# A change to a kernel

A Trainium2 kernel in Tile. Each change is traced through the code before it is run; then its result is given, and at the end why.

## The inputs

From the reference program:

~~~python
D_MODEL = 1024
BATCH = 1
SEQ = 1024
DEPTH = 2
HEAD_DIM = 64
ATTN_HEADS = 8
ATTN_KV_HEADS = 2
ATTN_GROUP = ATTN_HEADS // ATTN_KV_HEADS
WINDOW = 128
ATTN_BLOCK = 128
ROPE_THETA = 10000.0
RET_HEADS = 4
RET_DK = 64
RET_DV = 64
RET_CHUNK = 128
GLA_HEADS = 4
GLA_DK = 32
GLA_DV = 64
GLA_CHUNK = 64
GLA_GATE_RANK = 16
GLA_GATE_NORMALIZER = 16.0
EPS = 1e-6
ATTN_W = ATTN_HEADS * HEAD_DIM
RET_W = RET_HEADS * RET_DV
GLA_W = GLA_HEADS * GLA_DV
D_MIX = ATTN_W + RET_W + GLA_W
IN_SIZES = (
    ATTN_HEADS * HEAD_DIM, ATTN_KV_HEADS * HEAD_DIM, ATTN_KV_HEADS * HEAD_DIM, ATTN_W,
    RET_HEADS * RET_DK, RET_HEADS * RET_DK, RET_HEADS * RET_DV, RET_W,
    GLA_HEADS * GLA_DK, GLA_HEADS * GLA_DK, GLA_HEADS * GLA_DV, GLA_W,
    GLA_GATE_RANK,
)
D_IN = sum(IN_SIZES)
IN_SPLITS = [int(s) for s in np.cumsum(IN_SIZES)[:-1]]
kernel_name = "hymba_style_swa_retention_gla_hybrid"
_drawn_inputs = setup_inputs
def setup_inputs(seed: int = 0) -> dict:
    key = jax.random.key(seed)
    ks = jax.random.split(key, 16)
    f32 = jnp.float32
    x = jax.random.normal(ks[0], (BATCH, SEQ, D_MODEL), f32)
    c = jax.random.normal(ks[1], (BATCH, D_MODEL), f32)
    positions = jnp.broadcast_to(jnp.arange(SEQ, dtype=jnp.int32)[None, :], (BATCH, SEQ))
    w_mod = jax.random.normal(ks[2], (DEPTH, D_MODEL, 3 * D_MODEL), f32) * (0.5 * D_MODEL ** -0.5)
    b_mod = jax.random.normal(ks[3], (DEPTH, 3 * D_MODEL), f32) * 0.01
    pre_norm_gain = 1.0 + 0.02 * jax.random.normal(ks[4], (DEPTH, D_MODEL), f32)
    post_norm_gain = 1.0 + 0.02 * jax.random.normal(ks[5], (DEPTH, D_MODEL), f32)
    w_in = jax.random.normal(ks[6], (DEPTH, D_MODEL, D_IN), f32) * (D_MODEL ** -0.5)
    attn_sinks = 0.5 * jax.random.normal(ks[7], (DEPTH, ATTN_HEADS), f32)
    gla_gate_w = jax.random.normal(ks[8], (DEPTH, GLA_GATE_RANK, GLA_HEADS * GLA_DK), f32) * (GLA_GATE_RANK ** -0.5)
    gla_gate_b = 0.01 * jax.random.normal(ks[9], (DEPTH, GLA_HEADS * GLA_DK), f32)
    gla_norm_gain = 1.0 + 0.02 * jax.random.normal(ks[10], (DEPTH, GLA_DV), f32)
    w_out = jax.random.normal(ks[11], (DEPTH, D_MIX, D_MODEL), f32) * (D_MIX ** -0.5)
    return {"x": x, "c": c, "positions": positions, "w_mod": w_mod, "b_mod": b_mod,
            "pre_norm_gain": pre_norm_gain, "post_norm_gain": post_norm_gain, "w_in": w_in,
            "attn_sinks": attn_sinks, "gla_gate_w": gla_gate_w, "gla_gate_b": gla_gate_b,
            "gla_norm_gain": gla_norm_gain, "w_out": w_out}
def setup_inputs(seed=0):
    import zlib
    import numpy as np
    out = dict(_drawn_inputs(seed))
    spreads = {}
    factors = {'b_mod': 2.88,
     'pre_norm_gain': 3.588,
     'post_norm_gain': 6.445,
     'attn_sinks': 22.73,
     'gla_gate_b': 8.0,
     'gla_norm_gain': 8.0}
    for name, (base, spread) in spreads.items():
        noise = np.random.default_rng([zlib.crc32(name.encode()), seed]).standard_normal(out[name].shape)
        drawn = base * np.exp(spread * noise) if base else spread * noise
        out[name] = __import__('jax').numpy.asarray(drawn.astype(out[name].dtype))
    for name, factor in factors.items():
        out[name] = (out[name] * factor).astype(out[name].dtype)
    return out
~~~

## The kernel

This version passes the check below. Parts that the changes do not touch are left out, as marked.

~~~python
import math
from contextlib import ExitStack
import numpy as np
import concourse.bass as bass
import concourse.tile as tile
from concourse import bass_utils, mybir
from concourse._compat import with_exitstack
F32 = mybir.dt.float32
F32R = mybir.dt.float32r
I32 = mybir.dt.int32
AF = mybir.ActivationFunctionType
ALU = mybir.AluOpType
AX = mybir.AxisListType
P = 128
D = 1024
S = 1024
DEPTH = 2
NT = S // P
NP_ = NT // 2
KT = D // P
# ... lines 21 to 37 left out
SLOT = KT * 512
WIDE = KT * 544
# ... lines 40 to 43 left out
TOK = ((1, 2, 3, 4), (3, 4, 0, 1))
PLACE = []
for _t, _w in zip(TOK, (0, 2)):
    PLACE.append(dict(gg=_w, rg=5, rq=6, rk=_w, rv=5, gqk=6, gv=_w, kv=5, aq0=6, aq1=_w, ag0=5, ag1=_w,
                      o0=_t[0], o1=_t[1], o2=5, o3=6))
LOG_CLAMP = -24.0
def host_constants():
    f = np.float32
    c = {}
    c["ident"] = np.eye(P, dtype=f)
    i = np.arange(P)
    rope = np.power(f(10000.0), -np.arange(0, 64, 2, dtype=f) / f(64))
    ret = f(1.0) / np.power(f(10000.0), np.arange(32, dtype=f) / f(31))
    freq = np.concatenate([rope, ret]).astype(f)
    c["freq"] = np.broadcast_to(freq, (P, 64)).copy()
    c["causal"] = (i[:, None] <= i[None, :]).astype(f)
    c["mask2"] = ((i[:, None] <= i[None, :]) & (i[:, None] // 32 == i[None, :] // 32)).astype(np.int32)
    c["curmask"] = (i[:, None] >= i[None, :]).astype(np.int32)
    gam = 1.0 - 2.0 ** (-5.0 - np.arange(4, dtype=np.float64))
# ... lines 63 to 65 left out
    cdt = np.zeros((P, 2), f)
# ... lines 67 to 69 left out
    c["ones"] = np.ones((P, 4), f)
    r = np.ones((P, 256), f)
    r[:, ::32] = 0.0
    c["rmask"] = r
    c["hmask"] = (i[:, None] // 32 == np.arange(4)[None, :]).astype(f)
    return c
CONSTS = host_constants()
CNAMES = list(CONSTS)
@with_exitstack
# ... lines 79 to 85 stand in the diff
    bp = ctx.enter_context(tc.tile_pool(name="big", bufs=1))
    gp = ctx.enter_context(tc.tile_pool(name="work", bufs=2))
    ps = ctx.enter_context(tc.tile_pool(name="psum", bufs=3, space=bass.MemoryType.PSUM))
    dr = ctx.enter_context(tc.tile_pool(name="dram", bufs=1, space=bass.MemoryType.DRAM))
    uid = [0]
    def nm(s):
        uid[0] += 1
        return f"{s}_{uid[0]}"
    def mod_stage():
        return gp.tile([P, 512], F32, tag="sm8", name=nm("ms"), bufs=BMOD)
    def t2(dt=F32):
        return gp.tile([P, 512], dt, tag="t2", name=nm("t2"), bufs=B2)
    def t1(dt=F32):
        return gp.tile([P, 256], dt, tag="t1", name=nm("t1"), bufs=B1)
    def stage():
        return gp.tile([P, 512], F32, tag="st", name=nm("st"), bufs=BST)
    def small(w, dt=F32):
        return gp.tile([P, w], dt, tag="sm", name=nm("sm"), bufs=BS)
    def scores(name):
        t = gp.tile([P, 528], F32, tag="smx", name=nm(name), bufs=SMB)
        return t[:, 0:516].rearrange("p (h q) -> p h q", h=4)
    def mm():
        return ps.tile([P, 512], F32, tag="mm", name=nm("mm"), bufs=MMB)
    def aux(dt=F32):
        return ps.tile([P, 512], dt, tag="aux", name=nm("aux"), bufs=8 - MMB)
    def f(ap):
        return ap.bitcast(F32)
    arenas = [bp.tile([P, 2 * WIDE + SLOT], F32R, name="arena0")]
    def place(i):
        n, o, w = PLACES[i]
        return arenas[n][:, o:o + 2 * KT * w].rearrange("p (a k n) -> p a k n", a=2, k=KT)
    def both(x, y):
        return bass.AP(x.tensor, x.offset, [x.ap[0], (y.offset - x.offset, 2), (1, 256)])
    def eng(k):
        return G if EN[k] == "G" else V
    def copy(k, dst, src):
        if EN[k] == "A":
            A.activation(dst, src, AF.Copy)
        else:
            V.tensor_copy(dst, src)
    def dma(k, dst, src):
        {"S": nc.sync, "A": A, "P": G}[EN[k]].dma_start(dst, src)
    def h4(ap):
        return ap.rearrange("p (h q) -> p h q", h=4)
    clk = [0.0]
    jobs = []
    flags = {}
    def mult(dst, lhsT, rhs, start, stop, cost=None):
        T.matmul(dst, lhsT, rhs, start=start, stop=stop)
        if cost is not None:
            clk[0] += cost
            return
        n = 1
        for d in rhs.shape[1:]:
            n *= d
        c = n / 2400.0
        if rhs.dtype == F32R:
            c = max(c, 0.107 if lhsT.shape[-1] > 64 else 0.055)
        else:
            c = max(4 * c, 0.21 if n > 2 else 0.03)
        clk[0] += c
    def transp(dst, src, idn):
        T.transpose(dst, src, idn)
        clk[0] += 0.056 if src.dtype == F32R else 0.109
    def lat(key, l):
        return L[key + "@1"] if l and key + "@1" in L else L[key]
    def job(gen):
        jobs.append([clk[0], None, gen])
    def flag(name, lat=0.0):
        flags[name] = clk[0] + lat
    def ready(j):
        need = j[1]
        if need is not None and need not in flags:
# ... lines 159 to 170 left out
    def pump():
        moved = True
        while moved:
            moved = False
            for j in list(jobs):
                r = ready(j)
                if r is not None and r <= clk[0]:
                    step(j)
                    moved = True
                    break
    def await_flag(name):
        while name not in flags or flags[name] > clk[0]:
# ... lines 183 to 197 left out
    ident = cload("ident", eng=A)
    ones = cload("ones", eng=A)
    allones = ones[:, 0:1].to_broadcast((P, P))
    pos_i = gp.tile([8, P], I32, tag="t1", name="posi", bufs=B1)
    A.dma_start(pos_i, pos_in.rearrange("o (t p) -> (o t) p", p=P))
    freq = cload("freq", eng=A)
    c_act = cp.tile([P, 8], F32, name="c_act")
    th0 = small(8)
    A.activation(th0, c_nat, AF.Tanh, scale=0.5)
# ... lines 207 to 211 left out
    mixS = dr.tile([NT, P, 2, KT, P], F32, name="mixS")
    mixF = dr.tile([NT, P, KT, P], F32, name="mixF")
    aoS = dr.tile([NT, P, 4, P], F32, name="aoS")
    sgS = dr.tile([NT, P, 256], F32, name="sgS")
    srS = dr.tile([NT, P, 256], F32, name="srS")
# ... lines 217 to 219 left out
    modc = {}
    modg = {}
    def mod_rows(l, j, eng=nc.sync):
        rows = t1()[0:16, 0:P]
        eng.dma_start(rows[0:8, :], b_mod[l:l + 1, j * D:(j + 1) * D].rearrange("o (k p) -> (o k) p", p=P))
        eng.dma_start(rows[8:16, :], pre_g[l:l + 1, :].rearrange("o (k p) -> (o k) p", p=P))
        return rows
    def mod_rows_t(rows, pool=aux):
        pr = pool()
        transp(pr[:, 0:16], rows, ident[0:16, 0:16])
        rc = small(16)
        V.tensor_copy(rc, pr[:, 0:16])
        return rc
    def mod_cols(l, j, hh, pm, rc):
        res = modc[(l, j)]
        ks = slice(4 * hh, 4 * hh + 4)
        if j == 0:
            V.tensor_tensor(res[:, ks], pm[:, 0:4], rc[:, ks], ALU.add)
        else:
            col = small(4)
            V.tensor_tensor(col, pm[:, 0:4], rc[:, ks], ALU.add)
# ... lines 241 to 291 stand in the diff
            rows = mod_rows(l, j)
            yield lat("mod1", l)
            rc = mod_rows_t(rows)
        else:
            res = cp.tile([P, D], F32, name=nm("modg"), tag="modg")
            modg[l] = res
        for hh in range(2):
            c0 = j * D + 512 * hh
            acc = gp.tile([P, 512], F32, tag="acc", name=nm("acc"), bufs=1)
            if j == 2:
                G.memset(acc, 0.0)
                nc.sync.dma_start(acc[0:1, :], b_mod[l:l + 1, c0:c0 + 512])
            for k in range(KT):
                wt = mod_stage()
                dma("lwm", wt, w_mod[l, j, hh, :, k, :])
                if k == 0 and j < 2:
                    V.tensor_scalar(acc, wt, c_act[:, k:k + 1], None, ALU.mult)
                else:
                    V.scalar_tensor_tensor(acc, wt, c_act[:, k:k + 1], acc, ALU.mult, ALU.add)
                yield lat("mod2", l)
            yield lat("mod3", l)
            pm = aux()
            if j < 2:
                for b in range(4):
                    mult(pm[:, b:b + 1], acc[:, b * P:(b + 1) * P], ones[:, 0:1], True, True)
                mod_cols(l, j, hh, pm, rc)
                if j == 0:
                    flag(("modh", l, hh), lat("mod4", l))
            else:
                mult(pm, allones, acc, True, True)
                gain = mod_stage()
                nc.sync.dma_start(gain, post_g[l:l + 1, 512 * hh:512 * hh + 512].to_broadcast((P, 512)))
                V.tensor_tensor(res[:, 512 * hh:512 * hh + 512], pm, gain, ALU.mult)
            yield lat("mod5", l)
        flag(("mod", l, j), lat("mod6", l))
    def mod_all(l, js, after=None):
        if after is not None:
            yield (0.0, after)
        for j in js:
            yield from mod_third(l, j)
    sincos = cp.tile([P, NT, 2, 64], F32, name="sincos")
    TWO_PI = 2.0 * math.pi
    def cw_consts(scale):
        rest = TWO_PI
        cs = []
        for _ in range(4):
# ... lines 338 to 340 left out
            cs.append(v)
            rest -= v
        return [v * scale for v in cs]
    MAGIC = 1.5 * 2.0 ** 23
    posr = gp.tile([8, P], F32, tag="t1", name="posr", bufs=B1)
    V.tensor_copy(posr, pos_i)
    pposf = aux()
    transp(pposf[:, 0:8], posr, ident[0:8, 0:8])
    posf = small(8)
    V.tensor_copy(posf, pposf[:, 0:8])
    def tables():
# ... lines 352 to 360 stand in the diff
        V.tensor_scalar(nn, nn, MAGIC, None, ALU.subtract)
        yield
        for cv in cw_consts(4096.0):
            V.scalar_tensor_tensor(ang, nn, -cv, ang, ALU.mult, ALU.add)
            yield
        V.tensor_scalar(n2, ang, 1.0 / TWO_PI, MAGIC, ALU.mult, ALU.add)
        yield
        V.tensor_scalar(n2, n2, MAGIC, None, ALU.subtract)
        yield
        for i, cv in enumerate(cw_consts(1.0)):
            V.scalar_tensor_tensor(red, n2, -cv, red if i else ang, ALU.mult, ALU.add)
            yield
        V.tensor_scalar(red, red, PIF, -PIF, ALU.min, ALU.max)
        yield
        rv = red.rearrange("p (t k) -> p t k", t=NT)
        sn, cs = sincos[:, :, 0, :], sincos[:, :, 1, :]
        A.activation(cs, rv, AF.Sin, scale=0.5)
        A.activation(sn, rv, AF.Sin)
        V.scalar_tensor_tensor(cs, cs, -2.0, cs, ALU.mult, ALU.mult)
        yield
        V.tensor_scalar(cs, cs, 1.0, None, ALU.add)
    def tables_T():
        tbs = []
        for i in range(2):
            yield L["tt1"] if i == 0 else L["tt2"]
            pt = aux()
            for t in range(4):
                transp(pt[:, t * P:(t + 1) * P], sincos[:, 4 * i + t].rearrange("p s k -> p (s k)"), ident)
            tb = t2()
            A.activation(tb, pt, AF.Copy, scale=0.125)
            ts = slice(512 * i, 512 * i + 512)
            nc.sync.dma_start(tabS[:, :, :, ts].rearrange("s c k n -> (s c k) n"), tb)
            tbs.append(tb)
        yield L["tt3"]
        for b in range(4):
            nc.sync.dma_start(tab[32 * b:32 * b + 32], tabS[:, 1].rearrange("s k n -> k s n"))
        flag("tab", L["tt6"])
        for i in range(2):
            for h in range(4):
                yield L["tt4"]
                for j in range(2):
                    nc.sync.dma_start(tabA[h, :, j, 512 * i:512 * i + 512], tbs[i][64 * j:64 * j + 32])
    gnc = cp.tile([P, DEPTH], F32, name="gnc")
# ... lines 404 to 406 left out
    def convert():
        conv, st = flying.pop(0)
        conv(*st)
    def loader(l):
        while queue or flying:
            if queue:
                n, issue, conv = queue.pop(0)
                while flying and sum(len(s) for _, s in flying) + n > LAG + 1:
                    convert()
                flying.append((conv, issue()))
                yield lat("ld1", l)
            else:
                convert()
                yield lat("ld2", l)
        loading[0] = False
    loading = [False]
    def drain():
        while queue:
            n, issue, conv = queue.pop(0)
            while flying and sum(len(s) for _, s in flying) + n > LAG + 1:
                convert()
            flying.append((conv, issue()))
        while flying:
            convert()
    def request(l, n, issue, conv):
        queue.append((n, issue, conv))
        if not loading[0]:
            loading[0] = True
            job(loader(l))
# ... lines 436 to 441 stand in the diff
        src = w_out[l] if name[0] == "o" else w_in[l]
        wt = unit(l, name)
        sv = src[ORDER[name]]
        def issue(kc):
            st = stage().rearrange("p (k n) -> p k n", k=2)
            dma("lw", st, sv[:, 2 * kc:2 * kc + 2, :])
            return (st,)
        def conv(kc, st):
            hi, lo = (wt[:, a, 2 * kc:2 * kc + 2, 0:256] for a in range(2))
            if name[0] == "o" and kc == 3:
                A.activation(hi, st, AF.Copy, scale=gnc[:, l:l + 1])
                V.scalar_tensor_tensor(lo, st, gnc[:, l:l + 1], f(hi), ALU.mult, ALU.subtract)
            else:
                if first == 0:
                    A.activation(hi, st, AF.Copy)
                elif first == 1:
                    V.tensor_copy(hi, st)
                else:
                    copy(f"whi{kc}", hi, st)
# ... lines 461 to 478 stand in the diff
        return arenas[n][:, o:o + KT * 512].rearrange("p (a k n) -> p a k n", a=2, k=4)
    def sw_load(k, i, j):
        st = stage()
        dma("lw", st, w_last[j, 4 * i + k])
        return st
    def sw_split(name, k, st, key):
        w = sw(name)
        copy("sh" + key, w[:, 0, k], st)
        eng("sl" + key).tensor_tensor(w[:, 1, k], st, f(w[:, 0, k]), ALU.subtract)
    def sw_diff(dst, i, k, x, y):
        if i and k > 1:
            V.scalar_tensor_tensor(dst, x, gnc[:, DEPTH - 1:DEPTH], y, ALU.mult, ALU.subtract)
        else:
            eng("sd").tensor_tensor(dst, x, y, ALU.subtract)
    def sw_first(name):
        def conv(k, x, y=None):
            if y is not None:
                sw_diff(x, 0, k, x, y)
            if name[0] == "W" and name[1] == "1" and k > 1:
                w, g = sw(name), gnc[:, DEPTH - 1:DEPTH]
                A.activation(w[:, 0, k], x, AF.Copy, scale=g)
                V.scalar_tensor_tensor(w[:, 1, k], x, g, f(w[:, 0, k]), ALU.mult, ALU.subtract)
            else:
                sw_split(name, k, x, f"w{k}")
            if k == 3:
                flag(("sw", name))
        for k in range(4):
            if name == "T1":
                request(DEPTH - 1, 2, lambda k=k: (sw_load(k, 0, 1), sw_load(k, 0, 0)), lambda *s, k=k: conv(k, *s))
# ... lines 508 to 525 left out
    def accum(dst, lhs_of, rhs_of, ks=range(KT)):
        q = 0
        for a, b in PASSES:
            for k in ks:
                mult(dst, lhs_of(a, k), rhs_of(b, k), q == 0 and ks[0] == 0, q == 3 * len(ks) - 1 and ks[-1] == KT - 1)
                q += 1
                if q % (CHUNK if len(dst.shape) == 2 else CHUNK // 2 + 1) == 0:
                    pump()
    def project(dst, l, t, w, n=256, ks=range(KT)):
        if ks[-1] == KT - 1:
            await_flag(("hT", l, t))
        c = slice((t % 2) * P, (t % 2) * P + P)
        h = hT[(l, t // 2)]
        accum(dst, lambda a, k: h[:, a, k, c], lambda b, k: w[:, b, k, 0:n], ks)
    def project_T(pm, l, hf, w, c):
        h0, h1 = hT[(l, 2 * hf)], hT[(l, 2 * hf + 1)]
        accum(pm.rearrange("p (s n) -> p s n", s=2), lambda a, k: w[:, a, k, c:c + P],
              lambda b, k: both(h0[:, b, k, :], h1[:, b, k, :]))
    def project_P(pm, l, p, w, c):
        h = hT[(l, p)]
        accum(pm, lambda a, k: w[:, a, k, c:c + P], lambda b, k: h[:, b, k, 0:256])
    def rstd_of(ss, w, scale, eps):
        r = small(w)
        if isinstance(eps, float):
            V.tensor_scalar(r, ss, scale, eps, ALU.mult, ALU.add)
        else:
            V.scalar_tensor_tensor(r, ss, scale, eps, ALU.mult, ALU.add)
        G.tensor_tensor(r, r, mhalf[:, :w], ALU.pow)
        return r
    def rstd2(ss):
        sst = small(1)
# ... lines 557 to 667 stand in the diff
    rmask = cload("rmask")
    hmask = cload("hmask")
    reps = cload("reps")
    vdec = cload("vdec")
# ... lines 672 to 679 stand in the diff
        gat.append(gp.tile([P, NT * P], F32R, tag="kT1", name=nm("gaT"), bufs=1)[:, 0:512])
        G.memset(f(gat[-1]), 1.0)
# ... lines 682 to 685 left out
    def gla_tiles():
        for b in range(2):
            z_ = mix_tile(F32).rearrange("p a k q -> p (a k q)")
# ... lines 689 to 696 left out
    sinkn = small(16)
    nc.sync.dma_start(sinkn, sinks.rearrange("(o a) b -> o (a b)", o=1).to_broadcast((P, 16)))
    for l in range(DEPTH):
# ... lines 700 to 702 left out
    gwf = t1()
    G.memset(gwf, 0.0)
    for l in range(DEPTH):
        c = slice(P * l, P * l + P)
# ... lines 707 to 725 left out
    def new_kv():
        kv.clear()
        kv["kT"] = [gp.tile([P, NT * P], F32R, tag=f"kT{a}", name=nm("kT"), bufs=1) for a in range(2)]
# ... lines 729 to 771 left out
        for hf in range(2):
# ... lines 773 to 803 left out
        mx = small(4)
        V.tensor_reduce(mx, sm, AX.X, ALU.max, negate=True)
# ... lines 806 to 862 left out
    def silu2(pg):
        th = t1()
        A.activation(th, pg, AF.Tanh, scale=0.5)
        sg = t1()
        V.scalar_tensor_tensor(sg, th, 1.0, pg, ALU.add, ALU.mult)
        return sg
    def gla_logits(l, t, pg, pa):
        ga = small(16)
        A.activation(ga, pa, AF.Copy)
        g3 = gp.tile([P, 3, 16], F32R, tag="ga", name=nm("ga"), bufs=6)
        G.tensor_copy(g3[:, 0:3:2], ga.unsqueeze(1).to_broadcast((P, 2, 16)))
        G.tensor_tensor(g3[:, 1], ga, f(g3[:, 0]), ALU.subtract)
        dma("ssg", sgS[t], silu2(pg))
        yield lat("gz1", l)
        if t >= 4:
            yield (0.0, ("z", l, 0))
        pt = aux()
        transp(pt[0:48, 0:P], f(g3).rearrange("p a n -> p (a n)"), ident)
        A.activation(gat[l][0:48, (t % 4) * P:(t % 4 + 1) * P], pt[0:48, 0:P], AF.Copy)
        flag(("ga", l, t), lat("gz2", l))
    las = {}
    def gla_log(l, i):
        for t in range(4 * i, 4 * i + 4):
            yield (0.0, ("ga", l, t))
        z = aux()
        mult(z, gwt[:, l, :], gat[l], True, True)
        flag(("z", l, i))
        e, la = t2(), t2()
        A.activation(e, z, AF.Abs)
        V.tensor_scalar(la, z, 0.0, None, ALU.min)
        A.activation(e, e, AF.Exp, scale=-1.0)
        A.activation(e, e, AF.Ln, bias=1.0)
        V.tensor_tensor(la, la, e, ALU.subtract)
        V.tensor_scalar(la, la, 1.0 / 16.0, None, ALU.mult)
        las[(l, i)] = la
        flag(("la", l, i), lat("gl1", l))
# ... lines 899 to 925 left out
        g = gp.tile([P, 2, 25], F32, tag="gs", name=nm("gs"), bufs=2)
# ... lines 927 to 940 left out
    def gla_core(l, p, qk, vs):
# ... lines 942 to 949 left out
        q1, k1 = a1[:, 0:256], a1[:, 256:512]
# ... lines 951 to 1013 left out
        pm = mm()
# ... lines 1015 to 1029 left out
            rqT[0] = gp.tile([P, NT * P], F32, tag=f"kT{p // 2}", name=nm("rq"), bufs=1)
# ... lines 1031 to 1039 left out
    def ret_core(l, t, q, k, v):
# ... lines 1041 to 1082 left out
        sg = t1()
# ... lines 1084 to 1086 left out
        pm = mm()
# ... lines 1088 to 1090 left out
        A.activation(yg, pm, AF.Square, accum_out=ss[:, nh:nh + 1])
# ... lines 1092 to 1117 left out
    def finish(l, t, ss, yg, r=None):
        r = rstd2(ss) if r is None else r
        xt = [t2(), t2()]
        for j in range(2):
            sl = slice(512 * j, 512 * j + 512)
            dma("lx", xt[j], x_in[0, t * P:(t + 1) * P, sl] if l == 0 else xs[t, :, sl])
            V.scalar_tensor_tensor(xt[j], yg[j], r, xt[j], ALU.mult, ALU.add)
            dma("sx", out[0, t * P:(t + 1) * P, sl] if l == DEPTH - 1 else xs[t, :, sl], xt[j])
        yield lat("fin1", l)
        if l + 1 < DEPTH:
            yield from pre(l + 1, t, xt)
# ... lines 1129 to 1152 left out
    class Pair:
# ... lines 1154 to 1176 left out
            hl = [gp.tile([P, 512], F32R, tag="st", name=nm("a22"), bufs=BST).rearrange("p (k q) -> p k q", k=4)
                  for _ in range(2)]
# ... lines 1179 to 1181 left out
        def early(self):
# ... lines 1183 to 1185 left out
        def late(self):
# ... lines 1187 to 1194 left out
    def last_output(l, load_mix):
# ... lines 1196 to 1203 left out
        def summed(yg, bank, s, ss, nh, c=slice(0, 512)):
# ... lines 1205 to 1245 left out
        for p in range(PLAIN // 2, NP_):
# ... lines 1247 to 1275 left out
            if nxt:
                job(finish(l, e, ss[e][:, 0:2], yg[e]))
                pump()
            pm = mm()
# ... lines 1280 to 1282 left out
            if nxt:
                nxt.late()
                pump()
                pm = mm()
                prod(pm, a22, "T4")
                summed(yg[o][0], pm, s1, ss[o][:, 0:1], 0)
                job(finish(l, o, ss[o][:, 0:2], yg[o]))
                pump()
                continue
            pump()
            re = rstd2(ss[e][:, 0:2])
            h0, h1 = slice(0, 256), slice(256, 512)
            y, s = yg[o][0], ss[o]
            pm = mm()
# ... lines 1297 to 1299 left out
            pm = mm()
            prod(pm[:, h1], a22, "T4", c=h1)
            add(y[:, h1], pm[:, h1], s1[:, h1])
            A.activation(stage()[:, h1], y[:, h1], AF.Square, accum_out=s[:, 2:3])
            r = rstd2(s[:, 0:3:2])
            V.tensor_tensor(y[:, h1], y[:, h1], gcol[0][:, h1], ALU.mult)
# ... lines 1306 to 1322 stand in the diff
                pg = mm()
                if name == "gg":
                    project(pg[:, 0:272], l, t, w, 272)
                    job(gla_logits(l, t, pg[:, 0:256], pg[:, 256:272]))
                else:
                    project(pg[:, 0:256], l, t, w)
                    dma("ssr", srS[t], silu2(pg[:, 0:256]))
                pump()
            if p == NP_ - 1:
# ... lines 1332 to 1345 stand in the diff
        for p in range(NP_):
            job(gla_decays(l, p))
        G.memset(stR, 0.0)
        await_flag("tab")
        for p in range(NP_):
            last = p == NP_ - 1
            q = ret_q(l, p, used(l, "rq"))
            pump()
            if last:
                load(l, "gqk")
            ks = {}
            for name in ("rk", "rv"):
                w = used(l, name)
                for tt in range(2):
                    t = 2 * p + tt
                    pm = mm()
                    project(pm[:, 0:256], l, t, w)
                    src = pm[:, 0:256]
                    if name == "rv":
                        v = t1()
                        V.tensor_tensor(h4(v), h4(src), vdec.unsqueeze(2).to_broadcast((P, 4, 64)), ALU.mult)
                        job(ret_core(l, t, q, ks[tt], v))
                    else:
                        ks[tt] = ret_k(t, src)
                    pump()
                if last:
                    load(l, {"rk": "gv", "rv": "kv"}[name])
# ... lines 1373 to 1422 left out
        mx = {}
        def rows(d, hf, *i):
            return d[(slice(4 * hf, 4 * hf + 4), slice(None)) + i].rearrange("t p q -> p t q")
        def gate(g, hf, kk, pm):
# ... lines 1427 to 1439 left out
            ts = slice(0, 4)
            if l == DEPTH - 1:
# ... lines 1442 to 1444 left out
                ts = slice(0, min(t0 + 1, 4)) if t0 else slice(0, 4, 2)
# ... lines 1446 to 1451 left out
        for hf in range(2):
# ... lines 1453 to 1460 left out
        for hf in range(2):
# ... lines 1462 to 1472 left out
            if not hf:
# ... lines 1474 to 1476 left out
                else:
                    load(l, "o0")
                    load(l, "o1")
        if l == DEPTH - 1:
            last_output(l, load_mix)
            return
        mx[0] = load_mix(l, 0)
        await_flag(("mod", l, 2))
        for t in range(NT - 2):
            mx[t + 1] = load_mix(l, t + 1)
            ss = small(2)
            yg = [t2(), t2()]
            for nh in range(2):
                y_half(l, t, nh, mx[t], ss, yg[nh])
            job(finish(l, t, ss, yg))
            pump()
        hold = {}
        for t in range(NT - 2, NT):
            if t + 1 < NT:
                mx[t + 1] = load_mix(l, t + 1)
            hold[t] = (mx[t], small(2), [t2(), t2()])
            y_half(l, t, 0, hold[t][0], hold[t][1], hold[t][2][0])
        load(l + 1, "gg")
        for t in range(NT - 2, NT):
            r = None
            if t == NT - 1:
                r = y_last(l, hold[t][0], hold[t][1], hold[t][2][1])
            else:
                y_half(l, t, 1, hold[t][0], hold[t][1], hold[t][2][1])
            job(finish(l, t, hold[t][1], hold[t][2], r))
# ... lines 1507 to 1512 stand in the diff
        clk[0] = max(clk[0], min(r for r in map(ready, jobs) if r is not None))
        pump()
B2, B1, BS, BST, MMB, SMB, BMOD = 10, 8, 11, 5, 3, 3, 3
EN = {"shw0": "V", "shw1": "A", "shw2": "A", "shw3": "A", "slw0": "V", "slw1": "G", "slw2": "V", "slw3": "G", "sht2": "A", "sht3": "A", "sht4": "A", "slt2": "V", "slt3": "G", "slt4": "G", "sd": "V", "mh0": "A", "mh1": "A", "mh2": "A", "mh3": "A", "mf": "A", "ms0": "V", "ms1": "V", "ms2": "V", "ms3": "V", "yg0": "V", "yg1": "V", "ml0": "V", "ml1": "V", "ml2": "V", "ml3": "V", "mod0": "A", "mod1": "V", "qst": "S", "smh": "A", "sml": "S", "sm0": "S", "sm1": "S", "lao": "S", "sao": "S", "lmix": "S", "ssg": "S", "lsg": "S", "ssr": "S", "lsr": "S", "lx": "S", "sx": "A", "lw": "S", "lwm": "S", "whi0": "V", "whi1": "A", "whi2": "A", "whi3": "A", "wlo0": "V", "wlo1": "V", "wlo2": "V", "wlo3": "G", "xn0": "V", "xn1": "V", "hlo0": "V", "hlo1": "V", "rot0": "V", "rot1": "V", "rdec": "V", "kslo": "V", "qslo": "V", "vlo": "G", "kT": "A", "qT": "A", "sprev": "A", "pn": "G", "pf0": "A", "aoc": "A", "hng": "V", "mh": "A", "gso": "V", "mg": "V", "mgl": "V", "rT": "A", "rv": "A", "gv": "A", "gk": "A", "ak0": "V", "ak1": "V", "ak2": "V", "ak3": "V", "kd0": "G", "kd1": "G", "kd2": "G", "kx1": "G", "kx2": "G", "kx3": "V", "kx4": "V", "qb": "G", "stx": "V"}
L = {"tt6": 3.0, "sw1": 0.45, "ld1": 1.34, "ld2": 1.2, "ld1@1": 1.35, "ld2@1": 1.31, "swW00": 0.0, "swT1": 0.0, "swW11": 0.34, "swW10": 0.4, "tt1": 7.12, "tt2": 1.62, "tt3": 0.84, "tt4": 1.15, "tb1": 12.59, "tb2": 0.89, "rq1": 6.5, "pf3": 11.64, "pf1": 6.18, "pf2": 5.11, "mod1": 4.6, "mod2": 3.86, "mod3": 12.15, "mod4": 6.79, "mod5": 3.18, "mod6": 9.21, "pre1": 7.44, "kv1": 3.56, "kv2": 5.4, "aq1": 6.0, "aq7": 6.12, "ag1": 6.23, "aq2": 2.4, "aq6": 5.2, "aq3": 10.48, "aq4": 7.36, "aq5": 4.92, "hn1": 8.56, "hn2": 2.85, "gz1": 10.94, "gz2": 9.73, "gl1": 2.76, "gd3": 16.72, "gc1": 0.81, "gc2": 1.64, "gc3": 1.94, "gc4": 1.17, "gc6": 1.32, "gc5": 1.06, "rc1": 0.8, "rc2": 2.64, "rc3": 5.87, "rc4": 4.72, "fin1": 6.58, "lay1": 1.0, "gc4@1": 1.09, "mod2@1": 4.0, "mod3@1": 15.1, "mod5@1": 3.36, "mod6@1": 4.11, "pre1@1": 7.83, "kv1@1": 3.37, "kv2@1": 5.28, "aq1@1": 4.66, "aq7@1": 5.28, "ag1@1": 7.05, "aq2@1": 0.82, "aq6@1": 6.35, "aq3@1": 11.11, "aq4@1": 5.23, "aq5@1": 5.22, "hn1@1": 7.81, "hn2@1": 2.85, "gz1@1": 13.93, "gz2@1": 10.64, "gl1@1": 4.6, "gd3@1": 15.9, "gc1@1": 0.31, "gc2@1": 1.94, "gc3@1": 1.33, "gc6@1": 0.86, "gc5@1": 0.94, "rc1@1": 0.0, "rc2@1": 0.87, "rc3@1": 2.72, "rc4@1": 2.98, "fin1@1": 4.28, "lay1@1": 1.54}
CHUNK = 7
LAG = 2
# ... lines 1520 to 1526 stand in the diff
    arrays, ins, cst = {}, {}, {}
    heads = np.arange(512).reshape(2, 4, 64).transpose(1, 0, 2).reshape(-1)
    icols, orows = np.arange(D_IN), np.arange(D)
    icols[AG:AG + 512], orows[0:512] = AG + heads, heads
    icols[AQ:AQ + 512] = AQ + np.arange(512).reshape(2, 2, 2, 2, 32).transpose(1, 3, 0, 2, 4).reshape(-1)
    inputs = dict(inputs)
    w_in = np.asarray(inputs["w_in"])[:, :, icols]
    w_out = np.asarray(inputs["w_out"])[:, orows, :]
    def blocks(a, starts, n):
        return np.stack([a[:, :, c:c + n].reshape(-1, KT, P, n).transpose(0, 2, 1, 3) for c in starts], 1)
    inputs["w_in"] = blocks(w_in, [c for _, c in UNITS[:NIN]], 256)
# ... lines 1538 to 1543 stand in the diff
        arrays[f"in_{name}_dram"] = a
        ins[name] = nc.dram_tensor(f"in_{name}_dram", a.shape, mybir.dt.from_np(a.dtype), kind="ExternalInput").ap()
    for name in CNAMES:
        a = np.ascontiguousarray(CONSTS[name])
        arrays[f"cst_{name}_dram"] = a
        cst[name] = nc.dram_tensor(f"cst_{name}_dram", a.shape, mybir.dt.from_np(a.dtype), kind="ExternalInput").ap()
    out = nc.dram_tensor("out_0_dram", (1, S, D), F32, kind="ExternalOutput").ap()
    with tile.TileContext(nc) as tc:
        with tc.manual_schedule(engines={mybir.EngineType.PE}):
            trunk(tc, ins, cst, out)
    r = bass_utils.run_bass_kernel_spmd(nc, [arrays], core_ids=[0])
    return r.results[0]["out_0_dram"]
~~~

## The check

Each version is built for the chip and then run in the instruction-level simulator with its race detector on. The run must end, and the outputs must be finite and agree with the reference within bounds. A version can fail by a data race, a semaphore race, a deadlock, NaN or inf, wrong values, a read of memory that it has not written, or a refusal by the build. The simulator fills memory that was never written with NaN and refuses most reads of bytes that still belong to an earlier tile. Tile gives a tile its slot at its first write; tiles of one tag take their slots in the order in which the code first writes them, while other ready work may be reordered; a deadlock over slots is found when the kernel is built. The race detector takes semaphore waits and drains, with what follows from them, as order. Queue order serves between TensorE's matmuls and transposes, except in the row-tile case below; on another engine it does not order a compute instruction's write after an earlier compute instruction's read, whatever the distance. It also counts as data races, when nothing orders them, two engines on one PSUM bank and 32-partition quadrant, reads included; two matmuls from different row tiles of one tiling mode into one bank and quadrant; and two Pool instructions in which different Q7 cores both read or both write the same 16 partitions, the cores being counted from each operand's start partition. A wait on an engine's compute instruction covers its earlier compute instructions. Most reads of SBUF or PSUM bytes last written under another tensor's name are refused, padding included.

## Change 1, to the kernel above

~~~diff
--- before.py
+++ after.py
@@ -79,7 +79,7 @@
 def trunk(ctx: ExitStack, tc: tile.TileContext, ins, cst, out):
     nc = tc.nc
     V, A, G, T = nc.vector, nc.scalar, nc.gpsimd, nc.tensor
-    x_in, c_in, pos_in, w_mod, b_mod, pre_g, post_g, w_in, sinks, gw_in, gb_in, gn_in, w_out, w_ga, w_last = [
+    x_in, c_in, pos_in, w_mod, b_mod, pre_g, post_g, w_in, sinks, gw_in, gb_in, gn_in, w_out, w_ga, w_last, w_m0 = [
         ins[n] for n in _INS
     ]
     cp = ctx.enter_context(tc.tile_pool(name="const", bufs=1))
@@ -241,51 +241,6 @@
             V.scalar_tensor_tensor(res[:, ks], col, 1.0, rc[:, 8 + 4 * hh:12 + 4 * hh], ALU.add, ALU.mult)
     def mod_tile(l, j):
         modc[(l, j)] = cp.tile([P, KT], F32, name=nm(f"mod{j}"), tag=f"mod{j}")
-    def mod_first(rws, between):
-        for j in range(2):
-            mod_tile(0, j)
-        rc = []
-        shift, gain = modc[(0, 0)], modc[(0, 1)]
-        def finish(hh, row, acc):
-            pc = mm()
-            for b in range(4):
-                mult(pc[:, 4 + b:5 + b], acc[:, b * P:(b + 1) * P], ones[:, 0:1], True, True)
-            for b in range(4):
-                mult(pc[:, b:b + 1], row[0:1, b * P:(b + 1) * P], ones[0:1, 0:1], True, True)
-            ks = slice(4 * hh, 4 * hh + 4)
-            col = small(4)
-            V.tensor_tensor(col, pc[:, 4:8], rc[1][:, ks], ALU.add)
-            V.scalar_tensor_tensor(gain[:, ks], col, 1.0, rc[1][:, 8 + 4 * hh:12 + 4 * hh], ALU.add, ALU.mult)
-            V.tensor_tensor(shift[:, ks], pc[:, 0:4], rc[0][:, ks], ALU.add)
-            flag(("modh", 0, hh), 0.0)
-        late = None
-        for hh in range(2):
-            wm = [wp.tile([P, KT, 512], F32, name=nm("wm")) for _ in range(2)]
-            acc = t2()
-            row = gp.tile([1, 512], F32, tag="acc", name=nm("row"), bufs=1)
-            pm = mm()
-            for k0, k1 in ((0, 2), (2, 4), (4, 6), (6, 7), (7, 8)):
-                for j in range(2):
-                    nc.sync.dma_start(wm[j][:, k0:k1, :], w_mod[0, j, hh, :, k0:k1, :])
-            between(hh, -1)
-            for k in range(KT):
-                if k == 0:
-                    V.tensor_scalar(acc, wm[1][:, k], c_act[:, k:k + 1], None, ALU.mult)
-                else:
-                    mark[2] = V.scalar_tensor_tensor(acc, wm[1][:, k], c_act[:, k:k + 1], acc, ALU.mult, ALU.add)
-                mult(pm[0:1, :], c_act[:, k:k + 1], wm[0][:, k], k == 0, k == KT - 1)
-                if hh == 0 and k == 3:
-                    rc.extend(mod_rows_t(r_) for r_ in rws)
-                if late is not None and k == FIN:
-                    pump()
-                    finish(0, *late)
-                    pump()
-                between(hh, k)
-            A.activation(row, pm[0:1, :], AF.Copy)
-            if hh == 0:
-                late = (row, acc)
-        finish(1, row, acc)
-        pump()
     def mod_third(l, j):
         if j < 2:
             mod_tile(l, j)
@@ -352,9 +307,8 @@
         PIF = float(np.nextafter(np.float32(math.pi), np.float32(0)))
         tmp = mix_tile(F32).rearrange("p a k q -> p (a k q)").rearrange("p (i n) -> p i n", i=4)
         ang, nn, n2, red = (tmp[:, i] for i in range(4))
-        with tc.issue_after(mark[3].ins):
-            V.tensor_tensor(ang.rearrange("p (t k) -> p t k", t=NT), posf.unsqueeze(2).to_broadcast((P, NT, 64)),
-                            freq.unsqueeze(1).to_broadcast((P, NT, 64)), ALU.mult)
+        V.tensor_tensor(ang.rearrange("p (t k) -> p t k", t=NT), posf.unsqueeze(2).to_broadcast((P, NT, 64)),
+                        freq.unsqueeze(1).to_broadcast((P, NT, 64)), ALU.mult)
         yield
         V.tensor_scalar(nn, ang, 1.0 / (TWO_PI * 4096.0), MAGIC, ALU.mult, ALU.add)
         yield
@@ -436,6 +390,13 @@
     def used(l, name):
         await_flag(("w", l, name))
         return unit(l, name)
+    def low_gate(l, wt, eng_):
+        gt = wt[:, :, :, 256:272]
+        st = t1()
+        sg = st[:, 0:128].rearrange("p (k n) -> p k n", k=KT)
+        eng_.dma_start(sg, w_ga[l])
+        A.activation(gt[:, 0], sg, AF.Copy)
+        V.tensor_tensor(gt[:, 1], sg, f(gt[:, 0]), ALU.subtract)
     def load(l, name, first=None):
         if l >= DEPTH:
             return
@@ -461,18 +422,13 @@
                 e = G if first == 0 or name[0] == "o" and kc == 2 else eng(f"wlo{kc}")
                 e.tensor_tensor(lo, st, f(hi), ALU.subtract)
             if kc == 3:
-                if name == "gg":
-                    gt = wt[:, :, :, 256:272]
-                    st = t1()
-                    sg = st[:, 0:128].rearrange("p (k n) -> p k n", k=KT)
-                    nc.sync.dma_start(sg, w_ga[l])
-                    A.activation(gt[:, 0], sg, AF.Copy)
-                    V.tensor_tensor(gt[:, 1], sg, f(gt[:, 0]), ALU.subtract)
+                if name == "gg" and first is None:
+                    low_gate(l, wt, nc.sync)
                 flag(("w", l, name))
+        if first is not None:
+            return [lambda kc=kc: conv(kc, *issue(kc)) for kc in range(KT // 2)]
         for kc in range(KT // 2):
-            if first is not None:
-                conv(kc, *issue(kc))
-            else:
+            if True:
                 request(l, 1, lambda kc=kc: issue(kc), lambda st, kc=kc: conv(kc, st))
     def sw(name):
         n, o, _ = PLACES[SW[name]]
@@ -557,111 +513,143 @@
         V.tensor_tensor(sst, ss[:, 0:1], ss[:, 1:2], ALU.add)
         return rstd_of(sst, 1, 1.0 / D, EPS)
     hT = {}
-    mark = [None] * 4
-    eb = []
     def squares(xt, to):
         ss = small(2)
         for j in range(2):
             A.activation(to[j], xt[j], AF.Square, accum_out=ss[:, j:j + 1])
         return ss
-    def pre(l, t, xt, early=False, soon=False):
+    def pre(l, t, xt, xn=None):
         p, tt = divmod(t, 2)
         if tt == 0:
             hT[(l, p)] = place(TOK[l][p])
         h = hT[(l, p)]
-        xn = [t2(), t2()]
-        r = rstd2(squares(xt, xn))
+        junk = [t2(), t2()]
+        r = rstd2(squares(xt, junk))
+        xn = xn or junk
         for j in range(2):
             if EN[f"xn{j}"] == "A":
                 A.activation(xn[j], xt[j], AF.Copy, scale=r)
             else:
                 V.tensor_scalar(xn[j], xt[j], r, None, ALU.mult)
-        yield 0.5 if early else L["pf1"] if soon else lat("pre1", l)
-        at = {}
-        def turn(kt, bank, i):
-            at[kt] = bank[:, i * P:(i + 1) * P]
-            transp(at[kt], xn[kt // 4][:, kt % 4 * P:(kt % 4 + 1) * P], ident)
-        if early:
-            if not eb:
-                eb.extend((aux(), aux()))
-            x = aux()
-            for kt in range(KT):
-                turn(kt, x if kt < 4 else eb[kt // 6], kt if kt < 4 else 2 * t + kt % 2)
-        late = []
+        yield lat("pre1", l)
         for j in range(2):
             yield (0.0, ("modh", l, j))
-            if late:
-                with tc.issue_after(mark[2].ins):
-                    V.tensor_tensor(*late.pop(), ALU.subtract)
-            if not early:
-                x = aux()
-                for k in range(4):
-                    turn(4 * j + k, x, k)
+            x = aux()
+            at = [x[:, i * P:(i + 1) * P] for i in range(4)]
+            for k in range(4):
+                transp(at[k], xn[j][:, k * P:(k + 1) * P], ident)
             hf = t2()
             for k in range(4):
                 kt = 4 * j + k
                 ks = slice(k * P, (k + 1) * P)
                 gain, shift = modc[(l, 1)][:, kt:kt + 1], modc[(l, 0)][:, kt:kt + 1]
-                if kt < 6 if early else EN[f"mod{j}"] == "A":
-                    A.activation(hf[:, ks], at[kt], AF.Identity, scale=gain, bias=shift)
+                if EN[f"mod{j}"] == "A":
+                    A.activation(hf[:, ks], at[k], AF.Identity, scale=gain, bias=shift)
                 else:
-                    mark[3] = V.tensor_scalar(hf[:, ks], at[kt], gain, shift, ALU.mult, ALU.add)
+                    V.tensor_scalar(hf[:, ks], at[k], gain, shift, ALU.mult, ALU.add)
             hv = hf.rearrange("p (k n) -> p k n", k=4)
             hi = h[:, 0, 4 * j:4 * j + 4, tt * P:(tt + 1) * P]
             lo = h[:, 1, 4 * j:4 * j + 4, tt * P:(tt + 1) * P]
-            mark[0] = A.activation(hi, hv, AF.Copy)
-            if early and j == 0:
-                late.append((lo, hv, f(hi)))
-            else:
-                i = (V if early else eng(f"hlo{j}")).tensor_tensor(lo, hv, f(hi), ALU.subtract)
-                if early:
-                    mark[1] = i
+            A.activation(hi, hv, AF.Copy)
+            eng(f"hlo{j}").tensor_tensor(lo, hv, f(hi), ALU.subtract)
         flag(("hT", l, t), 3.0)
     def load_x(t, xt, eng_):
         for j in range(2):
             eng_.dma_start(xt[j], x_in[0, t * P:(t + 1) * P, 512 * j:512 * j + 512])
-    def pre_first(t):
-        xt = [t2(), t2()]
-        load_x(t, xt, nc.sync)
+    def pre_first(t, xt):
         yield L["pf3"] + L["pf2"] * (t - 4)
-        yield from pre(0, t, xt)
+        yield from pre(0, t, xt, xt)
     def mix_tile(dt=F32R):
         return gp.tile([P, 2, KT, P], dt, tag="mx", name=nm("mx"), bufs=2)
-    rws = [mod_rows(0, 0, A), mod_rows(0, 1, A)]
-    xe = {}
-    for t in range(2):
-        xk = gp.tile([P, D], F32, tag=f"kT{t}", name=nm("xk"), bufs=1)
-        xe[t] = [xk[:, 512 * j:512 * j + 512] for j in range(2)]
-        load_x(t, xe[t], A)
-    xm = mix_tile(F32).rearrange("p a k q -> p (a k q)")
-    for t in (2, 3):
-        xe[t] = [xm[:, 1024 * (t - 2) + 512 * j:1024 * (t - 2) + 512 * j + 512] for j in range(2)]
-    def between(hh, k):
-        if hh == 0 and k == -1:
-            load(0, "gg", 0)
-        elif hh == 0 and k == 3:
-            for t in range(2):
-                job(pre(0, t, xe[t], True))
-            pump()
-        elif hh == 0 and k == 5:
-            clk[0] += 0.6
-            pump()
-        elif hh == 1 and k == -1:
-            for t in (2, 3):
-                load_x(t, xe[t], nc.sync)
-    with tc.tile_pool(name="first", bufs=1) as wp:
-        mod_first(rws, between)
-    ap = ctx.enter_context(tc.tile_pool(name="big1", bufs=1))
-    arenas.append(ap.tile([P, 4 * SLOT], F32R, name="arena1"))
-    with tc.issue_after(mark[0].ins), tc.issue_after(mark[3].ins):
-        for t in (2, 3):
-            job(pre(0, t, xe[t], soon=True))
+    def x_pair():
+        xm = mix_tile(F32).rearrange("p a k q -> p (a k q)")
+        return [[xm[:, 1024 * i + 512 * j:1024 * i + 512 * j + 512] for j in range(2)] for i in range(2)]
+    def first_stage():
+        for j in range(2):
+            mod_tile(0, j)
+        shift, gain = modc[(0, 0)], modc[(0, 1)]
+        rws = [mod_rows(0, j, A) for j in range(2)]
+        low_gate(0, place(PLACE[0]["gg"]), A)
+        xk = [gp.tile([P, D], F32, tag=f"kT{t}", name=nm("xk"), bufs=1) for t in range(2)]
+        xe = [[x[:, 512 * j:512 * j + 512] for j in range(2)] for x in xk] + x_pair()
+        for t in range(4):
+            load_x(t, xe[t], A if t < 2 else nc.sync)
+        wm = bp.tile([P, 4 * SLOT], F32, tag="arena1", name="wm").rearrange("p (b k n) -> p b k n", b=KT, k=KT)
+        gg = load(0, "gg", 0)
+        sin = tables()
+        rc = [mod_rows_t(r_) for r_ in rws]
+        base = small(8)
+        V.tensor_scalar(base, rc[1][:, 0:8], 1.0, None, ALU.add)
+        sel = small(1)
+        V.tensor_reduce(sel, ident[:, 0:97:32], AX.X, ALU.add)
+        for t in range(4):
+            r = rstd2(squares(xe[t], [t2(), t2()]))
+            for j in range(2):
+                V.tensor_scalar(xe[t][j], xe[t][j], r, None, ALU.mult)
+        acc = [aux() for _ in range(4)]
+        pm = aux()
+        w = place(PLACE[0]["gg"])
+        for p in range(2):
+            hT[(0, p)] = place(TOK[0][p])
+        def products(b, ts):
+            for t in ts:
+                h = hT[(0, t // 2)]
+                c = slice((t % 2) * P, (t % 2) * P + P)
+                for i, (x, y) in enumerate(((0, 0), (0, 1), (1, 0))):
+                    mult(acc[t][:, 0:272], h[:, x, b, c], w[:, y, b, 0:272], b == 0 and i == 0, b == KT - 1 and i == 2)
+        for b in range(KT):
+            wb = wm[:, b]
+            for i in range(2):
+                nc.sync.dma_start(wb[:, 4 * i:4 * i + 4], w_m0[b, :, 4 * i:4 * i + 4].rearrange("p k j n -> p k (j n)"))
+            if b in (0, 2, 4, 5):
+                gg.pop(0)()
+            at = mm()
+            for t in range(4):
+                transp(at[:, t * P:(t + 1) * P], xe[t][b // 4][:, b % 4 * P:b % 4 * P + P], ident)
+            for k in range(KT):
+                g = k % 4
+                mult(pm[32 * g:32 * g + 32, 0:256], c_act[:, k:k + 1].to_broadcast((P, 32)), wb[:, k], k < 4, k > 3, 0.11)
+            row = t1()
+            A.activation(row, pm[:, 0:256], AF.Copy)
+            if b:
+                products(b - 1, (0, 1))
+            c0 = 256 + 2 * b
+            for j in range(2):
+                mult(pm[:, c0 + j:c0 + j + 1], row[:, j * P:(j + 1) * P], sel, True, True)
+            V.scalar_tensor_tensor(gain[:, b:b + 1], pm[:, c0 + 1:c0 + 2], base[:, b:b + 1], rc[1][:, 8 + b:9 + b],
+                                   ALU.add, ALU.mult)
+            V.tensor_tensor(shift[:, b:b + 1], pm[:, c0:c0 + 1], rc[0][:, b:b + 1], ALU.add)
+            hf = t2()
+            A.activation(hf, at, AF.Identity, scale=gain[:, b:b + 1], bias=shift[:, b:b + 1])
+            hv = hf.rearrange("p (s n) -> p s n", s=2)
+            hi, lo = (both(hT[(0, 0)][:, a, b, 0:256], hT[(0, 1)][:, a, b, 0:256]) for a in range(2))
+            A.activation(hi, hv, AF.Copy)
+            V.tensor_tensor(lo, hv, f(hi), ALU.subtract)
+            if b:
+                products(b - 1, (2, 3))
+            for _ in range(3):
+                next(sin, None)
+        for _ in sin:
+            pass
+        arenas.append(bp.tile([P, 4 * SLOT], F32R, tag="arena1", name="arena1"))
+        rg = load(0, "rg", 1)
+        rg.pop(0)()
+        products(KT - 1, range(4))
+        while rg:
+            rg.pop(0)()
+        for j in range(2):
+            flag(("modh", 0, j))
+        flag("tables", 2.0)
+        for t in range(4):
+            flag(("hT", 0, t))
+            job(gla_logits(0, t, acc[t][:, 0:256], acc[t][:, 256:272]))
+        job(gla_log(0, 0))
+        job(tables_T())
+    def late_x():
+        for t, xt in zip(range(4, NT), x_pair() + x_pair()):
+            load_x(t, xt, nc.sync)
+            job(pre_first(t, xt))
         pump()
-    with tc.issue_after(mark[0].ins), tc.issue_after(mark[1].ins):
-        load(0, "rg", 1)
-    for t in range(4, NT):
-        job(pre_first(t))
-    pump()
     causal = cload("causal")
     mask2 = cload("mask2", I32)
     curmask = cload("curmask", I32)
@@ -672,8 +660,7 @@
     cdt = cload("cdt")
     for r in range(2):
         nc.sync.dma_start(gnc[64 * r:64 * r + 64], gn_in.rearrange("l k -> k l"))
-    with tc.issue_after(mark[3].ins):
-        V.tensor_scalar(gnc, gnc, 0.5, None, ALU.mult)
+    V.tensor_scalar(gnc, gnc, 0.5, None, ALU.mult)
     kv = {}
     gat = []
     def new_ga():
@@ -1306,17 +1293,9 @@
             job(finish(l, e, None, yg[e], re))
             job(finish(l, o, None, yg[o], r))
             pump()
-    def table_job():
-        yield L["tb1"]
-        for _ in tables():
-            yield L["tb2"]
-        flag("tables", 2.0)
-        yield from tables_T()
-    gates_done = [0] * DEPTH
     def layer(l):
-        if l == 0:
-            job(table_job())
-        new_ga()
+        if l:
+            new_ga()
         def do_gates(name, p):
             w = used(l, name)
             for t in (2 * p, 2 * p + 1):
@@ -1332,14 +1311,16 @@
                 load(l, "rk" if name == "gg" else "rv")
             if name == "gg" and p % 2:
                 job(gla_log(l, p // 2))
-        for n in ((1, 1, 1, 1), (3, 1))[l]:
-            p0 = gates_done[l]
-            for name in ("gg", "rg"):
-                for p in range(p0, p0 + n):
-                    do_gates(name, p)
-            if l == 0 and p0 == 0:
-                load(l, "rq")
-            gates_done[l] += n
+        if l == 0:
+            for name, p in (("rg", 0), ("rg", 1), ("gg", 2), ("rg", 2), ("gg", 3), ("rg", 3)):
+                do_gates(name, p)
+                if name == "rg" and p == 0:
+                    load(l, "rq")
+        else:
+            for ps_ in ((0, 1, 2), (3,)):
+                for name in ("gg", "rg"):
+                    for p in ps_:
+                        do_gates(name, p)
         job(mod_all(l, (2,)))
         if l + 1 < DEPTH:
             job(mod_all(l + 1, (1, 0), ("mod", l, 2)))
@@ -1507,6 +1488,9 @@
             pump()
         load(l + 1, "rg")
         load(l + 1, "rq")
+    first_stage()
+    new_ga()
+    late_x()
     for l in range(DEPTH):
         layer(l)
     while jobs:
@@ -1520,7 +1504,7 @@
 VDB = 8
 FIN = 1
 _INS = ["x", "c", "positions", "w_mod", "b_mod", "pre_norm_gain", "post_norm_gain", "w_in", "attn_sinks",
-        "gla_gate_w", "gla_gate_b", "gla_norm_gain", "w_out", "w_ga", "w_last"]
+        "gla_gate_w", "gla_gate_b", "gla_norm_gain", "w_out", "w_ga", "w_last", "w_m0"]
 def kernel(**inputs):
     import concourse.bacc as _bacc
     nc = _bacc.Bacc("TRN2", target_bir_lowering=False, num_devices=1, dynamic_dma_scratch_size=1024)
@@ -1538,6 +1522,7 @@
     inputs["w_ga"] = blocks(w_in, [GA], 16)[:, 0]
     inputs["w_out"] = blocks(w_out, [c for _, c in UNITS[NIN:]], 256)[:DEPTH - 1]
     inputs["w_last"] = w_out[DEPTH - 1].reshape(KT, P, 2, 512).transpose(2, 0, 1, 3)
+    inputs["w_m0"] = np.asarray(inputs["w_mod"])[0, :, :2 * D].reshape(P, KT, 2, KT, P).transpose(3, 0, 1, 2, 4)
     inputs["w_mod"] = np.asarray(inputs["w_mod"]).reshape(DEPTH, P, KT, 3, 2, 512).transpose(0, 3, 4, 1, 2, 5)
     for name in _INS:
         a = np.ascontiguousarray(inputs[name])
~~~

### Trace

1. The hunks in order.
 - `trunk` and `_INS` gain `w_m0`. Both lists have 16 names.
 - `mod_first` goes, with its `wm`, `row` and `acc` tiles.
 - `tables` loses an `issue_after`.
 - `low_gate` is split out of `load`, and `load(..., first)` now returns four closures.
 - `pre` loses `early` and `soon` and gains `xn`.
 - `first_stage` is new. It uses tags kT0, kT1, mx, arena1, mod0, mod1, sm, st, t1 and t2, plus five `aux` banks and `mm` banks.
 - `late_x` is new and takes two mx tiles. Pools `first` and `big1` go, and arena1 moves into `bp`.
 - `table_job` and `gates_done` go. Layer 0 runs a fixed gate list, and `new_ga` is called before `late_x`.
 - The host builds `w_m0`.

2. Host layout. `w_mod[0, :, :2D]` reshaped to (128, 8, 2, 8, 128) reads row = 8p+k and column = 1024j+128b+n. The transpose gives [b, p, k, j, n]. The product 128*8*2*8*128 = 2097152 equals 1024*2048. The old `w_mod` reshape also splits rows as (P, KT), so `c_act[:, k]` matches the same rows. `wm` holds 16384 words, so n = 16384/64 = 256 = (j n). Each DMA moves [128, 4, 256] on both sides. Closed.

3. Does the modulation product come out right? For k=0..3, `start` is true on quadrant g=k. For k=4..7 it is false on quadrant k-4. The Trainium skill's PSUM page says `first_mm` clears bits per bank over the written quadrants only. k=1..3 therefore cannot clear quadrant 0, and k=4 adds onto k=0. Each quadrant holds 32 equal copies of its partial sum. `sel` sums `ident[:, 0:97:32]`, columns 0, 32, 64, 96, so it is 1 on those four partitions. `row[:, jP:(j+1)P]` as lhsT against `sel` adds one copy per quadrant: the full sum for 128 columns. All of k=0..7 is covered.

4. Can the column writes in the same bank spoil it? `pm[:, c0+j]` with start clears bits over the whole bank, but the 0:256 group is finished and already copied to `row`. Column c0 stays as data when j=1 clears bits. At the next b, k<4 starts afresh. c0 runs from 256 to 270, last column 271 < 512. VectorE reads of c0 and TensorE writes of the next block share a bank. Tile orders two engines within one bank, so no conflict remains. Every matmul has K=128, hence one row tile, and output starts 0/32/64/96 are the column tiles that the skill's TensorE page allows.

5. Gain and shift. `base` = b_mod+1, and gain = (pm[c0+1]+base)*rc[1][8+b], the same value as the removed (col+1)*g. Shift takes j=0 and `rc[0]`. The stt has one PSUM tensor input, so it is legal. Closed.

6. Writes through `both`. `hT[(0,0)]` is place 1 and `hT[(0,1)]` is place 2. The PLACES line is left out. `project_T` already joins the same two with `both(h0..., h1...)` at hf=0, so they share one tensor. Each operand fixes a and b, and 256 columns are contiguous in either width. The step between them fits within arena0's 12800 words, below the 32768 limit. `hf` holds tokens t at 128t, and `s n` splits tokens 0,1 from 2,3. The high part is written by ScalarE and the low part by VectorE, both as F32R outputs, so the F32R matmuls read what they need.

7. Are the gg weights ready for each `products`? Pops occur at b=0, 2, 4, 5 for kc=0, 1, 2, 3. products(0) and (1) run at b=1 and 2 and need kc 0. (2) and (3) at b=3 and 4 need kc 1. (4) and (5) at b=5 and 6 need kc 2, popped at b=4. (6) at b=7 and (7) after the loop need kc 3, popped at b=5. Columns 256:272 come from `low_gate(0, place(0), A)`, before any product. `wt` for gg is place 0, the same bytes. kc=3 also sets the `w` flag that do_gates(gg, 2) awaits.

8. Accumulation in `acc[t]`: start at b=0, i=0, stop at b=7, i=2. Each has its own bank, and 272 words fit. Pairs (0,0), (0,1), (1,0) give the split product.

9. PSUM slots. `aux` has 8-3 = 5: four `acc` and `pm`. The two `mod_rows_t` tiles are read and freed before. Nothing else in `first_stage` calls `aux`. Does a later `aux` precede the reads of `acc`? Each `gla_logits` reads pg and pa before its first yield, and the jobs are queued at the current clock, so the pump in `late_x` runs them. `tables_T` first yields 7.12, `pre_first` at least 11.64, and `gla_log` waits on `ga` flags. Every `acc` read is emitted ahead of the next `aux`.

10. Tag sm has 11 slots. `posf`, two rc, `base` and `sel` live long. The four tokens take twelve more. Would the twelfth tile wait on `posf`, read only at the first `next(sin)`? Slots come from a free pool, so six rotate among short-lived ss, sst and r. No cycle.

11. Tag mx has 2 slots: `x_pair` for tokens 2,3, then `tables`' tmp, first written at the end of b=0. `late_x` needs both again. The first is last read by the b=7 transposes, and the second is finished by `for _ in sin`. All these readers are emitted earlier. Other mx users sit in left-out lines (`gla_tiles`), so their call point cannot be traced. The gate list awaits hT(0,7) before the ret and decay work, by which time `pre` has consumed tokens 4..7.

12. Tag kT1: `xk[1]` is last read by transposes, then `new_ga` writes its tile. `new_ga` runs before the pump that reaches `gat[0]`, and `if l:` keeps it at one call per layer.

13. Arena1. `wm` and arena1 share one tag and size, 65536 bytes. Arena1's first write, rg's kc=0, follows the last `wm` read (b=7, k=7), already queued. Only places 1, 2 and 0 are touched before the append. Places 3 to 6 are written before they are read, so no byte under the name `wm` is read as arena1. The slot replaces `big1` of equal size, so space does not grow.

14. In-place scaling. `V.tensor_scalar(xe, xe, r)` overlaps exactly, and each element is read before it is written, at the same address. The Square outputs go to separate t2 junk. `pre(0, t, xt, xt)` does the same, and `xn or junk` picks the list.

15. Layer 0 order. gg 0,1 are done in `first_stage` with gla_log(0,0). gg 3 queues gla_log(0,1) and loads rk into place 0 after its last use. rg 3 loads rv into place 5 after its last use. `tables` and `modh` flags are set, and `tables_T` is queued and later sets `tab`. Each await has a setter. In the printed lines the removed `mark` and `eb` have no reader left.

16. No fault is found. The riskiest new access is the accumulation in `pm` by quadrants beside start-flagged columns. It closes on `k < 4` with g=k%4, and on the column products following the copy to `row`. What remains open is the mx use in unseen lines. The forecast is a pass.

Verdict before the run: it passes the check (chance of passing: 83 in 100).

### Result

The version passed the check.

## Why change 1 passed

A near version deadlocked:

~~~text
DeadlockException: Deadlock detected!
Tile acc_309_1957 (needed by I-1958, InstMemset from kernel.py::257) is waiting for a slot of tag 'acc' of pool 'work' (bufs=1); all of that tag's slots are held by acc_201_1258.
Tile gs_490_2927 (needed by I-2928, InstMemset from kernel.py::913) is waiting for a slot of tag 'gs' of pool 'work' (bufs=2); all of that tag's slots are held by gs_209_1280, gs_440_2645.
Tile xk_14_162 (needed by I-166, InstDMACopy from kernel.py::558) is waiting for a slot of tag 'kT1' of pool 'work' (bufs=1); all of that tag's slots are held by gaT_7_147.
[cut]
~~~

From that version to this one:

~~~diff
--- before.py
+++ after.py
@@ -111,5 +111,5 @@
     def f(ap):
         return ap.bitcast(F32)
-    arenas = [bp.tile([P, 2 * WIDE + SLOT], F32R, name="arena0"), bp.tile([P, 4 * SLOT], F32R, name="arena1")]
+    arenas = [bp.tile([P, 2 * WIDE + SLOT], F32R, name="arena0")]
     def place(i):
         n, o, w = PLACES[i]
@@ -575,5 +575,5 @@
         for t in range(4):
             load_x(t, xe[t], A if t < 2 else nc.sync)
-        wm = f(arenas[1]).rearrange("p (b k n) -> p b k n", b=KT, k=KT)
+        wm = bp.tile([P, 4 * SLOT], F32, tag="arena1", name="wm").rearrange("p (b k n) -> p b k n", b=KT, k=KT)
         gg = load(0, "gg", 0)
         sin = tables()
@@ -599,5 +599,5 @@
                     mult(acc[t][:, 0:272], h[:, x, b, c], w[:, y, b, 0:272], b == 0 and i == 0, b == KT - 1 and i == 2)
         for b in range(KT):
-            wb = wm[:, (b + 4) % KT]
+            wb = wm[:, b]
             for i in range(2):
                 nc.sync.dma_start(wb[:, 4 * i:4 * i + 4], w_m0[b, :, 4 * i:4 * i + 4].rearrange("p k j n -> p k (j n)"))
@@ -632,4 +632,5 @@
         for _ in sin:
             pass
+        arenas.append(bp.tile([P, 4 * SLOT], F32R, tag="arena1", name="arena1"))
         rg = load(0, "rg", 1)
         rg.pop(0)()
@@ -1488,6 +1489,6 @@
         load(l + 1, "rg")
         load(l + 1, "rq")
+    first_stage()
     new_ga()
-    first_stage()
     late_x()
     for l in range(DEPTH):
~~~

The weakest place is tag kT1, which has `bufs=1` and two users at the start: `xk[1]` in `first_stage`, and the gate tile of `new_ga`, created with `tag="kT1"` and first written by `G.memset(f(gat[-1]), 1.0)`.

Tile gives a slot at the first write, in code order. The passing version writes `first_stage()` and then `new_ga()`. `xk[1]` is loaded, scaled and read by the transposes, and only then does the gate tile take the slot.

No job needs `gat[0]` earlier. `first_stage` only queues its jobs (`gla_logits`, `gla_log(0, 0)` and `tables_T`), and the first `pump()` after that stands in `late_x`, after `new_ga`.

The near version called `new_ga()` first. Its message names the pair: `xk_14_162` waits for kT1, held by `gaT_7_147`. The gate tile is released only after `mult(z, gwt[:, l, :], gat[l], True, True)`. That matmul needs the `ga` flags, hence `acc`, hence `products`, hence the transposes of all four tokens, `xe[1]` in `xk[1]` included. The cycle is closed on any schedule.

The waits on `acc` and `gs` are likely downstream of it. The swap of the two calls alone was not run. The deciding rule, a slot taken at first write in code order, comes from the stated check; the message confirms the holder.

On a chip. No chip run of this version is shown, and a pass in the simulator leaves that open.

The trace in hindsight. The forecast was right. Step 12 decided it: "`xk[1]` is last read by transposes, then `new_ga` writes its tile", with `new_ga` ahead of the pump that reaches `gat[0]`. It fixes both sides of the order, though it does not spell out the cycle that the reverse order makes, and step 16 ranks the `pm` accumulation as riskier.

Steps 6 and 13 leaned on the left-out PLACES, step 9 on the left-out part of `ready`, and step 11 on the unseen call of `gla_tiles`. The pass settles the open mx doubt of step 11 for the build and the simulator.

To carry over. When a start-up stage and a long-lived tile share a tag with `bufs=1`, check which is first written in the code, and whether the long-lived tile's last reader depends on the stage. Check also that no job using that tile can be pumped before it is created.
